# A change to a kernel

A Trainium2 kernel in Tile. Each change is traced through the code before it is run; then its result is given, and at the end why.

## The inputs

From the reference program:

~~~python
D_MODEL = 1024
BATCH = 1
SEQ = 1024
DEPTH = 1
D_CONV = D_MODEL // 2
D_POOL = D_MODEL // 2
D_SC = D_MODEL // 2
CONV_A_K = 31
SC_K = 3
POOL_WINDOWS = (2, 4, 8, 16)
N_POOL_GROUPS = len(POOL_WINDOWS)
POOL_GROUP_DIM = D_POOL // N_POOL_GROUPS
POOL_OUT_DIM = D_MODEL // N_POOL_GROUPS
MAX_WINDOW = max(POOL_WINDOWS)
N_BRANCH = 3
PROJ_SPLITS = (D_CONV, 2 * D_CONV, 2 * D_CONV + D_POOL, 2 * D_CONV + D_POOL + D_SC,
               2 * D_CONV + D_POOL + 2 * D_SC, 2 * D_CONV + D_POOL + 3 * D_SC)
D_IN_PROJ = 2 * D_CONV + D_POOL + 3 * D_SC + N_BRANCH * D_MODEL
N_MEM = 256
XATTN_HEADS = 4
XATTN_HEAD_DIM = D_MODEL // XATTN_HEADS
MOE_GROUPS = 4
EXPERTS_PER_GROUP = 4
N_EXPERTS = MOE_GROUPS * EXPERTS_PER_GROUP
EXPERT_TOP_K = 2
D_EXPERT = D_MODEL // 4
EPS = 1e-6
kernel_name = "hybrid_gated_conv_pool_shortconv_hiermoe"
~~~

The reference program's inputs, by name, type and shape:

~~~text
x: float32 [1, 1024, 1024]
mem: float32 [1, 256, 1024]
norm_mix_g: float32 [1, 1024]
w_in: float32 [1, 1024, 6144]
conv_a_w: float32 [1, 31, 512]
conv_a_b: float32 [1, 512]
ln_a_g: float32 [1, 512]
ln_a_b: float32 [1, 512]
w_a_out: float32 [1, 512, 1024]
w_pool_grp: float32 [1, 4, 128, 256]
pool_scale: float32 [1, 1024]
conv_c_w: float32 [1, 3, 512]
w_c_out: float32 [1, 512, 1024]
w_o: float32 [1, 1024, 1024]
norm_x_g: float32 [1, 1024]
norm_mem_g: float32 [1, 1024]
w_xq: float32 [1, 1024, 1024]
w_xkv: float32 [1, 1024, 2048]
w_xo: float32 [1, 1024, 1024]
norm_ffn_g: float32 [1, 1024]
w_rg: float32 [1, 1024, 4]
b_rg: float32 [1, 4]
w_re: float32 [1, 1024, 16]
b_re: float32 [1, 16]
w_e_gate: float32 [1, 16, 1024, 256]
w_e_up: float32 [1, 16, 1024, 256]
w_e_down: float32 [1, 16, 256, 1024]
norm_f_g: float32 [1024]
~~~

## The kernel

This version passes the check below. Parts that the changes do not touch are left out, as marked.

~~~python
from contextlib import ExitStack
import concourse.bass as bass
import concourse.tile as tile
from concourse import mybir
from concourse.bass import ds
from concourse.masks import make_identity
from concourse._compat import with_exitstack
F32 = mybir.dt.float32
F32R = mybir.dt.float32r
I32 = mybir.dt.int32
AF = mybir.ActivationFunctionType
OP = mybir.AluOpType
AX = mybir.AxisListType
PSUM = bass.MemoryType.PSUM
DRAM = bass.MemoryType.DRAM
P = 128
D = 1024
S = 1024
KD = D // P
NT = S // P
NMEM = 256
NH = 4
NE = 16
# ... lines 24 to 27 left out
BIG = 1e30
YBLK = NE * P
NBLK = S // P
CW = {}
_off = 0
for _n, _w in (("conv_w", 4 * TAPS), ("conv_b", 4), ("ln_g", 4), ("ln_b", 4), ("pool_s", 8),
               ("conv_c", 12), ("gx", 8), ("gf", 8), ("cinv", 64)):
# ... lines 35 to 37 left out
class Split:
    def __init__(self, hi, lo):
        self.hi = hi
        self.lo = lo
    def __getitem__(self, i):
        return Split(self.hi[i], self.lo[i])
def mm3(nc, outs, lhs, rhs, first, last):
    for o, r in zip(outs, rhs):
        nc.tensor.matmul(o, lhsT=lhs.hi, rhs=r.hi, start=first, stop=False)
    for o, r in zip(outs, rhs):
        nc.tensor.matmul(o, lhsT=lhs.hi, rhs=r.lo, start=False, stop=False)
    for o, r in zip(outs, rhs):
        nc.tensor.matmul(o, lhsT=lhs.lo, rhs=r.hi, start=False, stop=last)
class Stream:
    def __init__(self, nc, raw_pool, raw_tag, rings, items, queue):
        self.nc = nc
        self.raw_pool = raw_pool
# ... lines 55 to 60 stand in the diff
        self.got = {}
        self.n_dma = 0
        self.n_split = 0
    def load_to(self, n):
        n = min(n, len(self.items))
        while self.n_dma < n:
            i = self.n_dma
            src = self.items[i][0]
            r = self.raw_pool.tile([P, D], F32, tag=self.raw_tag, bufs=self.raw_bufs, name=f"raw{i}")
            r = r[:, :src.shape[1]]
            self.queue.dma_start(r, src)
            self.raw[i] = r
            self.n_dma += 1
    def split_to(self, n):
        n = min(n, len(self.items))
        self.load_to(n)
# ... lines 77 to 83 stand in the diff
            w = raw.shape[1]
            hi = hi[:, :w]
            lo = lo[:, :w]
            g = self.items[i][1]
            if g is None:
                nc.scalar.copy(hi, raw)
                nc.vector.tensor_tensor(lo, raw, hi.bitcast(F32), op=OP.subtract)
            else:
                nc.scalar.activation(hi, raw, AF.Copy, scale=g)
                nc.vector.scalar_tensor_tensor(lo, raw, g, hi.bitcast(F32), op0=OP.mult, op1=OP.subtract)
            self.got[i] = Split(hi, lo)
            self.n_split += 1
    def get(self, i):
        self.split_to(i + 1)
        return self.got[i]
@with_exitstack
def kernel_body(ctx: ExitStack, tc: tile.TileContext, x, mem, rows, cols, w_in, w_ac,
                             w_pool, w_o, w_qT, w_kv, w_xo, w_r, b_r, w_e, out, dump=None):
    nc = tc.nc
    ctx.enter_context(tc.manual_schedule())
    pe, act, dve, pool_e = nc.tensor, nc.scalar, nc.vector, nc.gpsimd
    dram = ctx.enter_context(tc.tile_pool(name="dram", bufs=1, space=DRAM))
    a_d = dram.tile([KD, P, D], F32, name="a_d")
# ... lines 107 to 112 stand in the diff
    sm = ctx.enter_context(tc.tile_pool(name="sm", bufs=2, space=PSUM))
    small = ctx.enter_context(tc.tile_pool(name="small", bufs=3))
    def acc_tile(name):
        t = acc.tile([P, D], F32, tag="acc", name=name)
        return t
    def halves(ap):
# ... lines 119 to 123 left out
    def col(name, i=0):
        c = CW[name] + i
        return colt[:, c:c + 1]
    def rstd_of(ss, name):
        v = small.tile([P, 1], F32, tag="v", name=f"v_{name}")
        l = small.tile([P, 1], F32, tag="l", name=f"l_{name}")
        y = small.tile([P, 1], F32, tag="y", name=f"y_{name}")
        q = small.tile([P, 1], F32, tag="q", name=f"q_{name}")
        r = small.tile([P, 1], F32, tag="r", name=f"r_{name}")
        dve.tensor_scalar(v, ss, 1.0 / D, EPS, op0=OP.mult, op1=OP.add)
        act.activation(y, v, AF.Sqrt)
        dve.reciprocal(y, y)
        dve.scalar_tensor_tensor(q, y, v, y, op0=OP.mult, op1=OP.mult)
        dve.tensor_scalar(q, q, -0.5, 1.5, op0=OP.mult, op1=OP.add)
        dve.tensor_tensor(r, q, y, op=OP.mult)
        return r
    def sumsq(src, junk, name):
        ss = small.tile([P, 1], F32, tag="ss", name=f"ss_{name}")
        act.activation(junk, src, AF.Square, accum_out=ss)
        return ss
    def transposes(src, name, n=8):
        ps = acc_tile(f"tr_{name}")
        for k in range(n):
            pe.transpose(ps[:, k * P:(k + 1) * P], src[:, k * P:(k + 1) * P], ident)
        return ps
    def split_into(dst, src):
        act.copy(dst.hi, src)
        dve.tensor_tensor(dst.lo, src, dst.hi.bitcast(F32), op=OP.subtract)
    def k8(ap):
        return ap.rearrange("p (k c) -> p k c", k=8)
    mix = ExitStack()
    hpool = mix.enter_context(tc.tile_pool(name="hpool", bufs=1, reuse_waits="tile"))
    hT = Split(hpool.tile([P, KD, S], F32R, name="hTh"), hpool.tile([P, KD, S], F32R, name="hTl"))
    wpool = mix.enter_context(tc.tile_pool(name="wpool", bufs=3, reuse_waits="tile"))
    pre = ExitStack()
    pp = pre.enter_context(tc.tile_pool(name="pp", bufs=1, reuse_waits="tile"))
    memT = Split(pp.tile([P, KD, NMEM], F32R, name="memTh"), pp.tile([P, KD, NMEM], F32R, name="memTl"))
    kT = Split(pp.tile([P, KD, NMEM], F32R, name="kTh"), pp.tile([P, KD, NMEM], F32R, name="kTl"))
    vT = Split(pp.tile([P, KD, NMEM], F32R, name="vTh"), pp.tile([P, KD, NMEM], F32R, name="vTl"))
    g_mem = pp.tile([P, D], F32, name="g_mem")
    g_mix = pp.tile([P, D], F32, name="g_mix")
    xr = {}
    def load_rows(key, src):
        t = pp.tile([P, D], F32, tag="xr", bufs=3, name=f"xr_{key}")
        xr[key] = t
        return t, src
    for i in range(2):
        t, s = load_rows(f"m{i}", mem[i * P:(i + 1) * P, :])
        nc.sync.dma_start(t, s)
    items = [(w_kv[i], None) for i in range(16)] + [(w_qT[i], None) for i in range(8)] \
        + [(w_xo[i], None) for i in range(8)]
    st = Stream(nc, wpool, "raw", [(wpool, "wh", "wl", 3), (pp, "w2h", "w2l", 2)], items, nc.sync)
    make_identity(nc, ident)
    pool_e.dma_start(g_mem, rows[0:1, :].to_broadcast([P, D]))
    pool_e.dma_start(g_mix, rows[1:2, :].to_broadcast([P, D]))
    pool_e.dma_start(colt, cols)
    dve.memset(onesm, 1.0 / 512)
    dve.memset(epst, EPS)
    st.load_to(2)
    xn_of = {}
    def prep_square(key):
        xn = pp.tile([P, D], F32, tag="xn", bufs=2, name=f"xn_{key}")
        xn_of[key] = (xn, sumsq(xr[key], xn, key))
    def prep_scale(key, g):
        xn, ss = xn_of[key]
        dve.scalar_tensor_tensor(xn, xr[key], rstd_of(ss, key), g, op0=OP.mult, op1=OP.mult)
    def prep_tr(key):
        xn, _ = xn_of[key]
        xn_of[key] = transposes(xn, key)
    def prep_ev(key, dst):
        split_into(dst, k8(xn_of.pop(key)))
    def x_load(i):
        t, s = load_rows(i, x[i * P:(i + 1) * P, :])
        pool_e.dma_start(t, s)
# ... lines 198 to 201 left out
    st.split_to(1)
# ... lines 203 to 207 left out
    st.split_to(2)
    st.load_to(4)
    x_load(1)
    xparts = []
    for i in range(NT):
        def part0(i=i):
            if i + 2 < NT:
# ... lines 215 to 220 left out
    def xstep():
        if xparts:
            xparts.pop(0)()
    for c in range(16):
        st.load_to(c + 4)
        st.split_to(c + 3)
# ... lines 227 to 230 left out
        for k in range(KD):
            mm3(nc, [o], w[:, k * P:(k + 1) * P], [memT[:, k, :]], k == 0, k == KD - 1)
        xstep()
        if c % 4 == 3:
            dst = (kT if c < 8 else vT)[:, (c % 8) - 3:(c % 8) + 1, :]
            split_into(dst, ps.rearrange("p (f m) -> p f m", f=4))
    for h in range(NH):
        st.load_to(16 + 2 * h + 5)
        w = [st.get(16 + 2 * h), st.get(16 + 2 * h + 1)]
        st.split_to(16 + 2 * h + 3)
        for g in range(2):
            ps = acc_tile(f"A{h}_{g}")
# ... lines 243 to 246 left out
            ev = pp.tile([P, 4, NMEM], F32, tag="ev", bufs=2, name=f"Aev{h}_{g}")
            xstep()
            act.copy(ev, ps.rearrange("p (i m) -> p i m", i=4))
            nc.sync.dma_start(a_d[4 * g:4 * g + 4, :, h * NMEM:(h + 1) * NMEM].rearrange("i p m -> p i m"), ev)
            if g == 0:
                st.split_to(16 + 2 * h + 4)
    mst_items = []
    W_ITEM = {}
    def add_item(key, ap):
        W_ITEM[key] = len(mst_items)
        mst_items.append((ap, None))
# ... lines 258 to 280 left out
    for j in range(KD):
        h, mt = divmod(j, 2)
        w = [st.get(24 + 2 * h), st.get(24 + 2 * h + 1)]
        if mt == 0:
            st.load_to(24 + 2 * h + 5)
            st.split_to(24 + 2 * h + 3)
        else:
            st.split_to(24 + 2 * h + 4)
        if j == 6:
            mst.load_to(1)
        if j == 7:
            mst.load_to(2)
            mst.split_to(1)
        ps = acc_tile(f"VW{j}")
# ... lines 295 to 297 left out
        ev = pp.tile([P, D], F32, tag="ev", bufs=2, name=f"VWev{j}")
        xstep()
        act.copy(ev, ps)
        nc.sync.dma_start(vw_d[j], ev)
    while xparts:
        xstep()
    pre.close()
    if dump:
        dump("hTh", hT.hi.bitcast(F32))
        dump("hTl", hT.lo.bitcast(F32))
    mg_pool = ctx.enter_context(tc.tile_pool(name="mg", bufs=1, side="right", reuse_waits="tile"))
    merged = mg_pool.tile([P, KD, S], F32, name="merged")
    apool = ExitStack()
    ap_ = apool.enter_context(tc.tile_pool(name="convp", bufs=1, side="right", reuse_waits="tile"))
    mp = mix.enter_context(tc.tile_pool(name="mp", bufs=1, reuse_waits="tile"))
# ... lines 313 to 318 stand in the diff
            if fillers:
                fillers.pop(0)()
    conv = [ap_.tile([P, S], F32, name=f"conv{i}") for i in range(4)]
    def queue_conv(i, glu):
        def tap0():
            dve.tensor_scalar(conv[i], glu[:, 0:S], col("conv_w", i * TAPS), col("conv_b", i),
                              op0=OP.mult, op1=OP.add)
        fillers.append(tap0)
        for k in range(1, TAPS):
            fillers.append(lambda k=k: dve.scalar_tensor_tensor(
                conv[i], glu[:, k:k + S], col("conv_w", i * TAPS + k), conv[i], op0=OP.mult, op1=OP.add))
    steps = []
    def proj(key, ev, nfill):
        def mm():
            w = mst.get(W_ITEM[key])
            ps = acc_tile(f"ps_{key[1]}")
            for k in range(KD):
                mm3(nc, halves(ps), w[:, k * P:(k + 1) * P],
                    [hT[:, k, 0:512], hT[:, k, 512:1024]], k == 0, k == KD - 1)
            return ps
        steps.append((W_ITEM[key], mm, ev, nfill))
    sig = {}
    def ev_sig(key):
        def f(ps):
            t = tmp_tile(f"sig{key}")
# ... lines 344 to 346 left out
    def stage_a(i):
        proj(("in", T_AG + i), ev_sig(("a", i)), 5)
        def ev(ps):
            glu = ap_.tile([P, PADA + S], F32, tag="glu", bufs=2, name=f"glu{i}")
            pool_e.memset(glu[:, 0:PADA], 0.0)
            dve.tensor_tensor(glu[:, PADA:PADA + S], ps, sig.pop(("a", i)), op=OP.mult)
            queue_conv(i, glu)
        proj(("in", T_AV + i), ev, 5)
    def stage_p(g):
        w = 2 << g
        bh = mp.tile([P, S], F32R, tag="bh", bufs=4, name=f"ph{g}")
        bl = mp.tile([P, S], F32R, tag="bl", bufs=4, name=f"pl{g}")
        pooled = Split(bh, bl)
        def ev_u(ps):
            u = tmp_tile(f"u{g}", D + PADP)
            pool_e.memset(u[:, 0:PADP], 0.0)
# ... lines 363 to 366 left out
            while sh < w:
                nx = tmp_tile(f"s{g}_{sh}", D + PADP)
                dve.tensor_tensor(nx[:, lo + sh:], s[:, lo + sh:], s[:, lo:D + PADP - sh], op=OP.add)
# ... lines 370 to 372 left out
            r = tmp_tile(f"pool{g}")
            dve.scalar_tensor_tensor(r, s[:, PADP:], 1.0 / w, u[:, PADP:], op0=OP.mult, op1=OP.subtract)
            c0 = CW["cinv"] + g * 16
            dve.tensor_tensor(r[:, 0:16], s[:, PADP:PADP + 16], colt[:, c0:c0 + 16], op=OP.mult)
            dve.tensor_tensor(r[:, 0:16], r[:, 0:16], u[:, PADP:PADP + 16], op=OP.subtract)
# ... lines 378 to 381 left out
        for q in range(2):
# ... lines 383 to 388 left out
            def ev(ps, j=j):
                dve.scalar_tensor_tensor(merged[:, j, :], ps, col("pool_s", j), sig.pop(("p", j)),
                                         op0=OP.mult, op1=OP.mult)
            steps.append((W_ITEM[("pool", g)], mm, ev, 0))
    cbr = []
    def stage_c1(i):
        loc = {}
        def ev_x(ps):
            t = tmp_tile(f"cx{i}")
            act.copy(t, ps)
            loc["x"] = t
        def ev_c(ps):
            p = tmp_tile(f"cp{i}", 2 + S)
            pool_e.memset(p[:, 0:2], 0.0)
            dve.tensor_tensor(p[:, 2:2 + S], ps, loc["x"], op=OP.mult)
            c = tmp_tile(f"cc{i}")
# ... lines 405 to 411 left out
            b = Split(mp.tile([P, S], F32R, tag="bh", bufs=4, name=f"cbh{i}"),
                      mp.tile([P, S], F32R, tag="bl", bufs=4, name=f"cbl{i}"))
# ... lines 414 to 418 left out
    def stage_out(br, tg, j, bvec):
# ... lines 420 to 427 left out
        def ev(ps):
# ... lines 429 to 433 left out
    def ln_queue():
# ... lines 435 to 447 left out
        def f_cen(i, h):
            sl = conv[i][:, h * 512:(h + 1) * 512]
            dve.tensor_tensor(sl, sl, loc["mean", h], op=OP.subtract)
        def f_sq(i):
            q = tmp_tile(f"lnsq{i}")
# ... lines 453 to 455 left out
            else:
                dve.tensor_tensor(loc["t"], loc["t"], q, op=OP.add)
        def f_rstd(h):
            var = loc["var", h]
            if h == 0:
                loc["y"] = tmp_tile("lny")
            y = loc["y"][:, h * 512:(h + 1) * 512]
            act.activation(y, var, AF.Sqrt, bias=epst)
            dve.reciprocal(y, y)
        def f_newton(h):
            var = loc["var", h]
            if h == 0:
                loc["q"] = tmp_tile("lnq")
            y = loc["y"][:, h * 512:(h + 1) * 512]
            q = loc["q"][:, h * 512:(h + 1) * 512]
            dve.scalar_tensor_tensor(q, var, EPS, y, op0=OP.add, op1=OP.mult)
            dve.tensor_tensor(q, q, y, op=OP.mult)
            dve.tensor_scalar(q, q, -0.5, 1.5, op0=OP.mult, op1=OP.add)
# ... lines 474 to 476 left out
        def f_silu():
            for i in range(4):
                act.activation(conv[i], conv[i], AF.Silu, scale=col("ln_g", i), bias=col("ln_b", i))
        fillers.append(f_sum)
        fillers.append(lambda: f_add(2))
        fillers.append(lambda: f_add(3))
        for h in range(2):
            fillers.append(lambda h=h: f_red(h, "mean"))
        for i in range(4):
            for h in range(2):
                fillers.append(lambda i=i, h=h: f_cen(i, h))
        for i in range(4):
            fillers.append(lambda i=i: f_sq(i))
        for h in range(2):
            fillers.append(lambda h=h: f_red(h, "var"))
        fillers.append(lambda: (f_rstd(0), f_rstd(1)))
        for h in range(2):
            fillers.append(lambda h=h: f_newton(h))
        for i in range(4):
            fillers.append(lambda i=i: f_z(i))
        fillers.append(f_silu)
# ... lines 498 to 509 left out
    def split_s():
        fill(len(fillers))
        for i in range(4):
            b = Split(mp.tile([P, S], F32R, tag="bh", bufs=4, name=f"sh{i}"),
                      mp.tile([P, S], F32R, tag="bl", bufs=4, name=f"sl{i}"))
            split_into(b, conv[i])
            sbr.append(b)
    a_items = [(w_o[k], None) for k in range(KD)] + [(a_d[k], col("gx", k)) for k in range(KD)] \
        + [(vw_d[k], None) for k in range(KD)] + [(w_e[e, q], None) for e in range(NE) for q in range(6)]
    for n, (wi, mm, ev, nf) in enumerate(steps):
# ... lines 520 to 522 left out
        if n == s_at + 1:
            split_s()
            apool.close()
            w0p = ctx.enter_context(tc.tile_pool(name="w0p", bufs=1, side="right", reuse_waits="tile"))
            ast = Stream(nc, wpool, "raw", [(w0p, "wh3", "wl3", 3)], a_items, nc.sync)
        if n in (s_at + 6, s_at + 9, s_at + 12):
            ast.split_to((n - s_at) // 3 - 1)
        ahead = max(s[0] for s in steps[:n + 3])
        mst.load_to(ahead + 2)
        mst.split_to(ahead + 1)
        ps = mm()
        fill(nf)
        ev(ps)
# ... lines 536 to 590 stand in the diff
    def act_split(name):
        return Split(atp.tile([P, KD, P], F32R, tag="ah", bufs=2, name=f"ah{name}"),
                     atp.tile([P, KD, P], F32R, tag="al", bufs=2, name=f"al{name}"))
    def slot(t):
        return merged[:, :, t * P:(t + 1) * P]
    live = {}
    def post_norm(ps, t, key):
        dve.tensor_tensor(x1[:, t, :], ps, x1[:, t, :], op=OP.add)
        xn = row_tile(f"xn{key}{t}")
        ss = sumsq(x1[:, t, :], xn, f"{key}{t}")
        return xn, rstd_of(ss, f"{key}{t}")
    def post_w(ps, t):
        xn, r = post_norm(ps, t, "w")
        dve.tensor_scalar(xn, x1[:, t, :], r, None, op0=OP.mult)
        live["w", t] = xn
    def tr_back(key, t):
        ps = transposes(live.pop((key, t)), f"{key}{t}")
        act.copy(slot(t), k8(ps))
    def post_s(ps, t):
        sc = 1.0 / 16.0
        mx = sml.tile([P, NH], F32, tag="mx", name=f"mx{t}")
        sums = sml.tile([P, NH], F32, tag="sums", name=f"sums{t}")
        pr = row_tile(f"pr{t}")
        dve.tensor_reduce(mx, ps.rearrange("p (h m) -> p h m", h=NH), axis=AX.X, op=OP.max)
        dve.tensor_scalar(mx, mx, -sc, None, op0=OP.mult)
        for h in range(NH):
            sl = slice(h * NMEM, (h + 1) * NMEM)
            act.activation(pr[:, sl], ps[:, sl], AF.Exp, scale=sc, bias=mx[:, h:h + 1],
                           accum_out=sums[:, h:h + 1])
        dve.reciprocal(sums, sums)
        for h in range(NH):
            sl = slice(h * NMEM, (h + 1) * NMEM)
            dve.tensor_scalar(pr[:, sl], pr[:, sl], sums[:, h:h + 1], None, op0=OP.mult)
        live["s", t] = pr
# ... lines 625 to 630 stand in the diff
        q = sml.tile([P, NE], F32, tag="fm", name=f"fm_{name}")
        qm = sml.tile([P, 1], F32, tag="fmm", name=f"fmm_{name}")
        dve.tensor_reduce(mx, vals, axis=AX.X, op=OP.max)
        dve.scalar_tensor_tensor(q[:, :n], vals, mx, desc[:, :n], op0=OP.is_equal, op1=OP.mult)
        dve.tensor_reduce(qm, q[:, :n], axis=AX.X, op=OP.max)
        dve.tensor_scalar(sel, q[:, :n], qm, None, op0=OP.is_equal)
    def v_tr(t):
        ps = transposes(x1[:, t, :], f"v{t}")
        tT = row_tile(f"tT{t}")
        act.copy(tT, ps)
        live["vt", t] = tT
    def v_logits(t):
        tT = live.pop(("vt", t))
        pr = sm.tile([P, 512], F32, tag="sm", name=f"rt{t}")
        for k in range(KD):
# ... lines 646 to 653 stand in the diff
        mlf = ml.rearrange("p g e -> p (g e)")
# ... lines 655 to 675 stand in the diff
            dve.tensor_scalar(si, s[:, t, :], rowid[:, k, t:t + 1], None, op0=OP.mult)
            ohs.append((oh, si))
        live["oh", t] = ohs
    def v_slots(t):
        ohs = live.pop(("oh", t))
        pi = sm.tile([P, 512], F32, tag="sm", name=f"pi{t}")
        for b in range(2):
            for k, (oh, si) in enumerate(ohs):
                pe.matmul(pi[:, b * NE:(b + 1) * NE], lhsT=oh[:, b * P:(b + 1) * P], rhs=si, start=k == 0, stop=k == 1)
        dve.tensor_tensor(idxf.rearrange("p b e -> p (b e)"), idxf.rearrange("p b e -> p (b e)"),
                          pi[:, 0:2 * NE], op=OP.add)
    posts = [post_w, post_s, post_v]
    mids = {}
    for t in range(NT):
        mids[t + 1, 1] = [lambda t=t: tr_back("w", t)]
        mids[8 + t + 1, 1] = [lambda t=t: tr_back("s", t)]
    for t in range(NT):
        g = 16 + t
        for key, f in (((g + 1, 0), v_tr), ((g + 1, 1), v_logits), ((g + 2, 0), v_rank), ((g + 2, 1), v_slots)):
            mids.setdefault(key, []).append(lambda t=t, f=f: f(t))
    def mid(g, h):
        for f in mids.get((g, h), []):
            f()
    splits = {}
    def act_split_of(g):
# ... lines 701 to 706 stand in the diff
        stage, t = divmod(g, 8)
        a = splits.pop(g)
        ps = acc_tile(f"at{g}")
        w = [ast.get(stage * 8 + k) for k in range(KD)]
        act_split_of(g + 1)
        for k in range(KD):
            mm3(nc, halves(ps), a[:, k, :], halves(w[k]), k == 0, k == KD - 1)
# ... lines 714 to 727 stand in the diff
    v_slots(6)
    v_rank(7)
# ... lines 730 to 765 stand in the diff
    def gather(e, b):
        dst = mslot("x")
# ... lines 768 to 773 stand in the diff
    def x_ev(ps, dst, h):
        split_into(dst[:, 4 * h:4 * h + 4, :], k8(ps)[:, 4 * h:4 * h + 4, :])
    def gate_up(xs, w, name):
        ps = sm.tile([P, 512], F32, tag="sm", name=f"gu{name}")
        for k in range(KD):
            c0 = (k % 2) * 512
# ... lines 780 to 786 stand in the diff
    def act_tr0(sg, name):
        ps = sm.tile([P, 512], F32, tag="sm", name=f"at{name}")
        for f in range(2):
# ... lines 790 to 797 stand in the diff
        for f in range(2):
            mm3(nc, [ps[:, h * 512:(h + 1) * 512]], aT[:, f * P:(f + 1) * P],
                [w[4 + f][:, h * 512:(h + 1) * 512]], f == 0, f == 1)
    def y_out(ps, rows_i):
        ys = mslot("y")
# ... lines 803 to 811 stand in the diff
        dve.tensor_reduce(gv, e4, axis=AX.X, op=OP.add)
        dve.tensor_tensor(m2, m2, m1, op=OP.subtract)
# ... lines 814 to 866 stand in the diff
            pa1 = act_tr0(sg1, f"b{e}")
            down(yps, aT, w, 1)
            aT1 = act_tr1(pa1, f"b{e}")
            yp1 = acc_tile(f"yb{e}")
            down(yp1, aT1, w, 0)
            down(yp1, aT1, w, 1)
            y_out(yp1, rowi[:, 1, e:e + 1])
        with cmp.Else():
# ... lines 875 to 907 stand in the diff
    v = {n: np.asarray(a) for n, a in inputs.items()}
    def col_tiles(w, k):
        return w.reshape(k, P, w.shape[1] // P, P).transpose(2, 1, 0, 3).reshape(-1, P, k * P)
    def chan(w, n):
        return w.reshape(n, P).T
    def taps(w):
# ... lines 914 to 921 left out
    a["rows"] = np.stack([v["norm_mem_g"][0], v["norm_mix_g"][0], v["norm_ffn_g"][0], v["norm_f_g"]])
    a["cols"] = np.concatenate([
        taps(v["conv_a_w"][0]), chan(v["conv_a_b"][0], 4), chan(v["ln_a_g"][0], 4), chan(v["ln_a_b"][0], 4),
        chan(v["pool_scale"][0], 8), taps(v["conv_c_w"][0]), chan(v["norm_x_g"][0], 8), chan(v["norm_ffn_g"][0], 8),
        np.broadcast_to(cinv.reshape(1, 64), (P, 64))], axis=1)
    a["w_in"] = col_tiles(v["w_in"][0], KD)
    a["w_ac"] = np.stack([col_tiles(v[n][0], 4).reshape(4, 2, P, 512).transpose(0, 2, 1, 3).reshape(4, P, D)
                          for n in ("w_a_out", "w_c_out")])
    a["w_pool"] = v["w_pool_grp"][0]
    a["w_o"] = v["w_o"][0].reshape(KD, P, D)
    a["w_qT"] = v["w_xq"][0].T.reshape(KD, P, D)
    a["w_kv"] = col_tiles(v["w_xkv"][0], KD)
    a["w_xo"] = v["w_xo"][0].reshape(KD, P, D)
    a["w_r"] = np.concatenate([v["w_rg"][0], v["w_re"][0]], axis=1).reshape(KD, P, 20).transpose(1, 0, 2)
    a["b_r"] = np.concatenate([v["b_rg"], v["b_re"]], axis=1)
    gu = np.stack([v["w_e_gate"][0], v["w_e_up"][0]], axis=2).reshape(NE, 4, 2, P, 512)
    gu = gu.transpose(0, 1, 3, 2, 4).reshape(NE, 4, P, D)
    a["w_e"] = np.concatenate([gu, v["w_e_down"][0].reshape(NE, 2, P, D)], axis=1)
    return {n: np.ascontiguousarray(a[n]) for n in _ARGS}
def kernel(**inputs):
# ... lines 942 to 946 left out
    for name, a in _layout(inputs).items():
        arrays[f"in_{name}_dram"] = a
        args.append(nc.dram_tensor(f"in_{name}_dram", a.shape, mybir.dt.from_np(a.dtype), kind="ExternalInput").ap())
    args.append(nc.dram_tensor("out_0_dram", (S, D), F32, kind="ExternalOutput").ap())
# ... lines 951 to 953 left out
    return np.asarray(r.results[0]["out_0_dram"]).reshape(1, S, D)
~~~

## The check

Each version is built for the chip and then run in the instruction-level simulator with its race detector on. The run must end, and the outputs must be finite and agree with the reference within bounds. A version can fail by a data race, a semaphore race, a deadlock, NaN or inf, wrong values, a read of memory that it has not written, or a refusal by the build. The simulator fills memory that was never written with NaN and refuses most reads of bytes that still belong to an earlier tile. Tile gives a tile its slot at its first write; tiles of one tag take their slots in the order in which the code first writes them, while other ready work may be reordered; a deadlock over slots is found when the kernel is built.

## Change 1, to the kernel above

~~~diff
--- before.py
+++ after.py
@@ -55,6 +55,7 @@
         self.raw_tag = raw_tag
         self.raw_bufs = 3
         self.rings = rings
+        self.rings_of = lambda i: self.rings[i % len(self.rings)]
         self.items = items
         self.queue = queue
         self.raw = {}
@@ -77,7 +78,7 @@
         nc = self.nc
         while self.n_split < n:
             i = self.n_split
-            pool, th, tl, nb = self.rings[i % len(self.rings)]
+            pool, th, tl, nb = self.rings_of(i)
             hi = pool.tile([P, D], F32R, tag=th, bufs=nb, name=f"wh{i}")
             lo = pool.tile([P, D], F32R, tag=tl, bufs=nb, name=f"wl{i}")
             raw = self.raw.pop(i)
@@ -107,6 +108,8 @@
     vw_d = dram.tile([KD, P, D], F32, name="vw_d")
     t_d = dram.tile([S, D], F32, name="t_d")
     y_d = dram.tile([2 * S + P, D], F32, name="y_d")
+    x2_d = dram.tile([S, D], F32, name="x2_d")
+    tab_d = dram.tile([S, 4], F32, name="tab_d")
     idx_d = dram.tile([NE * (NBLK - 2), P], I32, name="idx_d")
     const = ctx.enter_context(tc.tile_pool(name="const", bufs=1))
     acc = ctx.enter_context(tc.tile_pool(name="acc", bufs=3, space=PSUM))
@@ -313,6 +316,10 @@
     def tmp_tile(name, w=D):
         t = mp.tile([P, D + PADP], F32, tag="tmp", bufs=4, name=name)
         return t[:, :w]
+    zt = tmp_tile("zt")
+    pool_e.memset(zt, 0.0)
+    for n in range(2 * S // P + 1):
+        pool_e.dma_start(y_d[n * P:(n + 1) * P, :], zt)
     fillers = []
     def fill(n):
         for _ in range(n):
@@ -536,55 +543,70 @@
     if dump:
         dump("merged", merged)
     mix.close()
-    xpool = ctx.enter_context(tc.tile_pool(name="xpool", bufs=1, reuse_waits="tile"))
+    rp = ctx.enter_context(tc.tile_pool(name="rp", bufs=1, reuse_waits="tile"))
+    att = ExitStack()
+    xpool = att.enter_context(tc.tile_pool(name="xpool", bufs=1, reuse_waits="tile"))
     x1 = xpool.tile([P, NT, D], F32, name="x1")
-    grow = xpool.tile([P, D], F32, tag="grow", name="grow")
+    sml = att.enter_context(tc.tile_pool(name="sml", bufs=2, reuse_waits="tile"))
+    atp = att.enter_context(tc.tile_pool(name="atp", bufs=1, reuse_waits="tile"))
+    ringp = ctx.enter_context(tc.tile_pool(name="ringp", bufs=1, side="right", reuse_waits="tile"))
+    NB = 7
+    ring_a = (w0p, "wh3", "wl3", 3)
+    ring_b = (ringp, "wh7", "wl7", NB)
+    EW = 24
+    late_rings = [ring_b] * NB + [ring_a] * 3
+    def rings_of(i):
+        if i < EW:
+            return ring_a if i % 10 < 3 else ring_b
+        return late_rings[min((i - EW) % 12, 10)]
+    ast.rings_of = rings_of
+    ast.raw_pool = ringp
+    ast.raw_tag = "raw2"
+    ast.raw_bufs = 4
+    grow = xpool.tile([P, D], F32, name="grow")
     w_rt = xpool.tile([P, KD, 20], F32, name="w_rt")
     b_rt = xpool.tile([P, 20], F32, name="b_rt")
-    rp = ctx.enter_context(tc.tile_pool(name="rp", bufs=1, reuse_waits="tile"))
-    ringp = ctx.enter_context(tc.tile_pool(name="ringp", bufs=1, side="right", reuse_waits="tile"))
-    sml = ctx.enter_context(tc.tile_pool(name="sml", bufs=2, reuse_waits="tile"))
-    atp = ctx.enter_context(tc.tile_pool(name="atp", bufs=1, reuse_waits="tile"))
-    ast.rings = [ast.rings[0]] * 3 + [(ringp, "wh7", "wl7", 6)] * 6
-    ast.raw_pool = ringp
-    ast.raw_tag = "raw2"
-    ast.raw_bufs = 3
-    for t in range(NT):
-        pool_e.dma_start(x1[:, t, :], x[t * P:(t + 1) * P, :])
-    pool_e.dma_start(grow, rows[2:3, :].to_broadcast([P, D]))
-    pool_e.dma_start(w_rt, w_r)
-    pool_e.dma_start(b_rt, b_r.to_broadcast([P, 20]))
-    for k in range(KD):
-        dve.tensor_scalar(w_rt[:, k, :], w_rt[:, k, :], col("gf", k), None, op0=OP.mult)
-    iota256 = rp.tile([P, 256], F32, name="iota256")
-    pool_e.iota(iota256, pattern=[[1, 256]], base=0, channel_multiplier=0, allow_small_or_imprecise_dtypes=True)
-    desc = rp.tile([P, NE], F32, name="desc")
-    pool_e.iota(desc, pattern=[[-1, NE]], base=NE, channel_multiplier=0, allow_small_or_imprecise_dtypes=True)
+    iota256 = xpool.tile([P, 256], F32, name="iota256")
+    desc = xpool.tile([P, NE], F32, name="desc")
+    tri = xpool.tile([P, P], F32, name="tri")
     rowid = rp.tile([P, 2, NT], F32, name="rowid")
-    pool_e.iota(rowid, pattern=[[S, 2], [P, NT]], base=1, channel_multiplier=1, allow_small_or_imprecise_dtypes=True)
     dumpid = rp.tile([P, 1], F32, name="dumpid")
-    pool_e.iota(dumpid, pattern=[[0, 1]], base=2 * S + 1, channel_multiplier=1, allow_small_or_imprecise_dtypes=True)
-    tri = rp.tile([P, P], F32, name="tri")
-    pool_e.iota(tri, pattern=[[1, P]], base=0, channel_multiplier=-1, allow_small_or_imprecise_dtypes=True)
-    dve.tensor_scalar(tri, tri, 0.0, None, op0=OP.is_gt)
     ones = rp.tile([P, P], F32, name="ones")
-    dve.memset(ones, 1.0)
     lg = rp.tile([P, NT, 20], F32, name="lg")
     s1 = rp.tile([P, NT, NE], F32, name="s1")
     s2 = rp.tile([P, NT, NE], F32, name="s2")
-    rank = rp.tile([P, NT, NE], F32, name="rank")
+    gs = rp.tile([P, NT, 4], F32, name="gs")
+    rank = rp.tile([P, NT, 20], F32, name="rank")
     gm = rp.tile([P, NT], F32, name="gm")
     m1 = rp.tile([P, NT], F32, name="m1")
     m2 = rp.tile([P, NT], F32, name="m2")
     r12 = rp.tile([P, 2, NT], F32, name="r12")
-    msum = rp.tile([P, NE], F32, name="msum")
-    dve.memset(msum, 0.0)
+    msum = rp.tile([P, 20], F32, name="msum")
     idxf = rp.tile([P, 2, NE], F32, name="idxf")
-    dve.memset(idxf, 0.0)
     rowi = rp.tile([P, 2, NE], I32, name="rowi")
     toki = rp.tile([P, 2, NE], I32, name="toki")
-    cnt = rp.tile([P, NE], F32, name="cnt")
-    cnti = rp.tile([P, NE + 1], I32, name="cnti")
+    cnti = rp.tile([P, 20], I32, name="cnti")
+    cntf = rp.tile([P, 20], F32, name="cntf")
+    def x_again(t):
+        if t < NT:
+            pool_e.dma_start(x1[:, t, :], x[t * P:(t + 1) * P, :])
+    def routing_loads():
+        pool_e.dma_start(grow, rows[2:3, :].to_broadcast([P, D]))
+        pool_e.dma_start(w_rt, w_r)
+        pool_e.dma_start(b_rt, b_r.to_broadcast([P, 20]))
+        small_int = dict(allow_small_or_imprecise_dtypes=True)
+        pool_e.iota(iota256, pattern=[[1, 256]], base=0, channel_multiplier=0, **small_int)
+        pool_e.iota(desc, pattern=[[-1, NE]], base=NE, channel_multiplier=0, **small_int)
+        pool_e.iota(rowid, pattern=[[S, 2], [P, NT]], base=1, channel_multiplier=1, **small_int)
+        pool_e.iota(dumpid, pattern=[[0, 1]], base=2 * S + 1, channel_multiplier=1, **small_int)
+        pool_e.iota(tri, pattern=[[1, P]], base=0, channel_multiplier=-1, **small_int)
+    def routing_consts():
+        for k in range(KD):
+            dve.tensor_scalar(w_rt[:, k, :], w_rt[:, k, :], col("gf", k), None, op0=OP.mult)
+        dve.tensor_scalar(tri, tri, 0.0, None, op0=OP.is_gt)
+        dve.memset(ones, 1.0)
+        dve.memset(msum, 0.0)
+        dve.memset(idxf, 0.0)
     def row_tile(name):
         t = atp.tile([P, D], F32, tag="xn", bufs=3, name=name)
         return t
@@ -625,6 +647,7 @@
     def post_v(ps, t):
         xn, r = post_norm(ps, t, "v")
         dve.scalar_tensor_tensor(xn, x1[:, t, :], r, grow, op0=OP.mult, op1=OP.mult)
+        pool_e.dma_start(x2_d[t * P:(t + 1) * P, :], x1[:, t, :])
         pool_e.dma_start(t_d[t * P:(t + 1) * P, :], xn)
         live["v", t] = r
     def first_max(vals, n, sel, mx, name):
@@ -646,8 +669,8 @@
             pe.matmul(pr[:, 0:20], lhsT=tT[:, k * P:(k + 1) * P], rhs=w_rt[:, k, :], start=k == 0, stop=k == KD - 1)
         dve.scalar_tensor_tensor(lg[:, t, :], pr[:, 0:20], live.pop(("v", t)), b_rt, op0=OP.mult, op1=OP.add)
         gsel = sml.tile([P, 4], F32, tag="gsel", name=f"gsel{t}")
-        first_max(lg[:, t, 0:4], 4, gsel, gm[:, t:t + 1], f"g{t}")
-        dve.tensor_scalar(gsel, gsel, -1.0, BIG, op0=OP.add, op1=OP.mult)
+        first_max(lg[:, t, 0:4], 4, gs[:, t, :], gm[:, t:t + 1], f"g{t}")
+        dve.tensor_scalar(gsel, gs[:, t, :], -1.0, BIG, op0=OP.add, op1=OP.mult)
         ml = sml.tile([P, 4, 4], F32, tag="ml", name=f"ml{t}")
         dve.tensor_tensor(ml, lg[:, t, 4:20].rearrange("p (g e) -> p g e", g=4),
                           gsel[:, :, None].to_broadcast([P, 4, 4]), op=OP.add)
@@ -655,21 +678,22 @@
         first_max(mlf, NE, s1[:, t, :], m1[:, t:t + 1], f"a{t}")
         dve.scalar_tensor_tensor(mlf, s1[:, t, :], -2.0 * BIG, mlf, op0=OP.mult, op1=OP.add)
         first_max(mlf, NE, s2[:, t, :], m2[:, t:t + 1], f"b{t}")
-        both = sml.tile([P, NE], F32, tag="both", name=f"both{t}")
-        dve.tensor_tensor(both, s1[:, t, :], s2[:, t, :], op=OP.add)
+        both = sml.tile([P, 20], F32, tag="both", name=f"both{t}")
+        dve.tensor_tensor(both[:, 0:NE], s1[:, t, :], s2[:, t, :], op=OP.add)
+        dve.tensor_copy(both[:, NE:20], gs[:, t, :])
         live["both", t] = both
     def v_rank(t):
         both = live.pop(("both", t))
         prk = sm.tile([P, 512], F32, tag="sm", name=f"rk{t}")
-        pe.matmul(prk[:, 0:NE], lhsT=ones, rhs=msum, start=True, stop=False)
-        pe.matmul(prk[:, 0:NE], lhsT=tri, rhs=both, start=False, stop=True)
-        dve.tensor_copy(rank[:, t, :], prk[:, 0:NE])
+        pe.matmul(prk[:, 0:20], lhsT=ones, rhs=msum, start=True, stop=False)
+        pe.matmul(prk[:, 0:20], lhsT=tri, rhs=both, start=False, stop=True)
+        dve.tensor_copy(rank[:, t, :], prk[:, 0:20])
         dve.tensor_tensor(msum, msum, both, op=OP.add)
         junk = sml.tile([P, NE], F32, tag="junk", name=f"junk{t}")
         ohs = []
         for k, s in ((0, s1), (1, s2)):
             r = r12[:, k, t:t + 1]
-            dve.scalar_tensor_tensor(junk, s[:, t, :], 1.0, rank[:, t, :], op0=OP.mult, op1=OP.mult, accum_out=r)
+            dve.scalar_tensor_tensor(junk, s[:, t, :], 1.0, rank[:, t, 0:NE], op0=OP.mult, op1=OP.mult, accum_out=r)
             oh = atp.tile([P, 256], F32, tag="oh", bufs=2, name=f"oh{k}_{t}")
             dve.tensor_scalar(oh, iota256, r, None, op0=OP.is_equal)
             si = sml.tile([P, NE], F32, tag=f"si{k}", name=f"si{k}_{t}")
@@ -701,6 +725,8 @@
         if g < 24:
             splits[g] = act_split(f"g{g}")
             split_into(splits[g], slot(g % 8))
+    x_again(0)
+    x_again(1)
     act_split_of(0)
     ast.split_to(8)
     for g in range(24):
@@ -714,14 +740,17 @@
             if k == 3:
                 mid(g, 0)
         mid(g, 1)
+        x_again(g + 2)
+        if g == 8:
+            routing_loads()
+        if g == 10:
+            routing_consts()
         if t == 0:
-            ast.split_to(stage * 8 + 9)
-            ast.load_to(stage * 8 + 12)
+            ast.split_to(stage * 8 + 10)
+            ast.load_to(stage * 8 + 14)
         if t == 7:
             ast.split_to(stage * 8 + 16)
         posts[stage](ps, t)
-        if dump and g == 7:
-            dump("x1", x1)
     v_tr(7)
     v_rank(6)
     v_logits(7)
@@ -730,36 +759,32 @@
     v_slots(7)
     if dump:
         dump("x2", x1)
+    att.close()
+    ET = mybir.EngineType
+    CALC = [ET.PE, ET.Activation, ET.DVE]
+    CALC_P = CALC + [ET.Pool]
+    mo = ctx.enter_context(tc.tile_pool(name="mo", bufs=1, reuse_waits="tile"))
+    ring_c = (mo, "wh2", "wl2", 12 - 3 - NB)
+    late_rings.append(ring_c)
     def slot_rows(src, rows_i, toks_i, n, name):
-        e = sml.tile([P, n], F32, tag="se", bufs=1, name=f"se{name}")
-        g = sml.tile([P, n], F32, tag="sg2", bufs=1, name=f"sg{name}")
+        e = mo.tile([P, n], F32, tag="se", name=f"se{name}")
+        g = mo.tile([P, n], F32, tag="sg2", name=f"sg{name}")
         dve.tensor_scalar(e, src, 0.0, dumpid, op0=OP.is_equal, op1=OP.mult)
         dve.scalar_tensor_tensor(e, src, -1.0, e, op0=OP.add, op1=OP.add)
-        dve.tensor_copy(rows_i, e)
         dve.tensor_scalar(g, e, float(S), -float(S), op0=OP.is_ge, op1=OP.mult)
         dve.tensor_tensor(g, g, e, op=OP.add)
+        dve.tensor_copy(rows_i, e)
         dve.tensor_scalar(e, g, float(S), None, op0=OP.is_lt)
-        dve.tensor_tensor(g, g, e, op=OP.mult)
-        dve.tensor_copy(toks_i, g)
+        dve.tensor_tensor(toks_i, g, e, op=OP.mult)
     def flat(ap):
         return ap.rearrange("p b e -> p (b e)")
     slot_rows(flat(idxf), flat(rowi), flat(toki), 2 * NE, "m")
     pc = sm.tile([P, 512], F32, tag="sm", name="pc")
-    pe.matmul(pc[:, 0:NE], lhsT=ones, rhs=msum, start=True, stop=True)
-    dve.tensor_copy(cnti[:, 0:NE], pc[:, 0:NE])
-    cmax = sml.tile([P, 1], F32, tag="cmax", name="cmax")
-    dve.tensor_reduce(cmax, pc[:, 0:NE], axis=AX.X, op=OP.max)
-    dve.tensor_copy(cnti[:, NE:NE + 1], cmax)
-    pool_e.dma_start(grow, rows[3:4, :].to_broadcast([P, D]))
-    if dump:
-        dump("rowi", rowi)
-        dump("cnti", cnti)
-        dump("rank", rank)
-        dump("s1", s1)
-        dump("s2", s2)
-    mslots = {"x": 0, "y": 0}
+    pe.matmul(pc[:, 0:20], lhsT=ones, rhs=msum, start=True, stop=True)
+    mslots = {"x": 0, "y": 0, "f": 0}
     def mslot(kind):
-        i = mslots[kind] % 4 + (0 if kind == "x" else 4)
+        n, base = {"x": (3, 0), "y": (2, 3), "f": (3, 5)}[kind]
+        i = mslots[kind] % n + base
         mslots[kind] += 1
         return merged[:, i, :]
     xg = {}
@@ -768,6 +793,14 @@
         pool_e.indirect_dma_start(out=dst, out_offset=None, in_=t_d[:, :],
                                   in_offset=bass.IndirectOffsetOnAxis(ap=toki[:, b, e:e + 1], axis=0))
         xg[e, b] = dst
+    def count_of(e, engines):
+        return nc.values_load(cnti[0:1, e:e + 1], engines=engines, min_val=0, max_val=S)
+    gather(0, 0)
+    dve.tensor_copy(cntf, pc[:, 0:20])
+    dve.tensor_copy(cnti, cntf)
+    def xs_tile(name):
+        return Split(mo.tile([P, KD, P], F32R, tag="xh", bufs=3, name=f"xh{name}"),
+                     mo.tile([P, KD, P], F32R, tag="xl", bufs=3, name=f"xl{name}"))
     def x_tr(src, ps, ks):
         for k in ks:
             pe.transpose(ps[:, k * P:(k + 1) * P], src[:, k * P:(k + 1) * P], ident)
@@ -780,7 +813,7 @@
             mm3(nc, [ps], xs[:, k, :], [w[k // 2][:, c0:c0 + 512]], k == 0, k == KD - 1)
         return ps
     def act_of(ps, name):
-        sg = atp.tile([P, 256], F32, tag="sg", bufs=2, name=f"sg{name}")
+        sg = mo.tile([P, 256], F32, tag="sg", bufs=2, name=f"sg{name}")
         act.activation(sg, ps[:, 0:256], AF.Silu)
         dve.tensor_tensor(sg, sg, ps[:, 256:512], op=OP.mult)
         return sg
@@ -790,8 +823,8 @@
             pe.transpose(ps[:, f * P:(f + 1) * P], sg[:, f * P:(f + 1) * P], ident)
         return ps
     def act_tr1(ps, name):
-        aT = Split(atp.tile([P, 2 * P], F32R, tag="aTh", bufs=2, name=f"aTh{name}"),
-                   atp.tile([P, 2 * P], F32R, tag="aTl", bufs=2, name=f"aTl{name}"))
+        aT = Split(mo.tile([P, 2 * P], F32R, tag="aTh", bufs=2, name=f"aTh{name}"),
+                   mo.tile([P, 2 * P], F32R, tag="aTl", bufs=2, name=f"aTl{name}"))
         split_into(aT, ps[:, 0:2 * P])
         return aT
     def down(ps, aT, w, h):
@@ -803,9 +836,33 @@
         act.copy(ys, ps)
         pool_e.indirect_dma_start(out=y_d[:, :], out_offset=bass.IndirectOffsetOnAxis(ap=rows_i, axis=0),
                                   in_=ys, in_offset=None)
-    EW = 24
-    def late_weights():
-        e4 = sml.tile([P, NT, 4], F32, tag="e4", bufs=1, name="e4")
+    grow2 = mo.tile([P, D], F32, name="grow2")
+    tab = mo.tile([P, NT, 4], F32, name="tab")
+    stab = mo.tile([P, NT, 4], F32, name="stab")
+    posf = mo.tile([P, NT], F32, name="posf")
+    posi = mo.tile([P, NT], I32, name="posi")
+    cum = mo.tile([P, 5], F32, name="cum")
+    flagf = mo.tile([P, 4, NT], F32, name="flagf")
+    flagi = mo.tile([P, 4, NT], I32, name="flagi")
+    e4 = mo.tile([P, NT, 4], F32, name="e4")
+    gv = mo.tile([P, NT], F32, name="gv")
+    q_end = mo.tile([P, NT], F32, name="q_end")
+    def order_a():
+        pool_e.iota(q_end, pattern=[[P, NT]], base=P, channel_multiplier=0, allow_small_or_imprecise_dtypes=True)
+        pool_e.dma_start(grow2, rows[3:4, :].to_broadcast([P, D]))
+        dve.memset(cum[:, 0:1], 0.0)
+        for g in range(4):
+            dve.tensor_tensor(cum[:, g + 1:g + 2], cum[:, g:g + 1], cntf[:, NE + g:NE + g + 1], op=OP.add)
+        dve.tensor_tensor(e4, rank[:, :, NE:20], cum[:, None, 0:4].to_broadcast([P, NT, 4]), op=OP.add)
+        dve.tensor_tensor(e4, e4, gs, op=OP.mult)
+        dve.tensor_reduce(posf, e4, axis=AX.X, op=OP.add)
+        dve.tensor_copy(posi, posf)
+        for g in range(4):
+            dve.tensor_scalar(flagf[:, g, :], q_end, cum[:, g + 1:g + 2], None, op0=OP.is_le)
+    def order_b():
+        for g in range(3, 0, -1):
+            dve.tensor_tensor(flagf[:, g, :], flagf[:, g, :], flagf[:, g - 1, :], op=OP.subtract)
+        dve.tensor_copy(flagi, flagf)
         for t in range(NT):
             dve.tensor_scalar(e4[:, t, :], lg[:, t, 0:4], gm[:, t:t + 1], None, op0=OP.subtract)
         act.activation(e4, e4, AF.Exp)
@@ -814,53 +871,88 @@
         act.activation(m2, m2, AF.Exp)
         dve.tensor_scalar(m1, m2, 1.0, None, op0=OP.add)
         dve.tensor_tensor(gv, gv, m1, op=OP.mult)
-        dve.reciprocal(wts[:, 0, :], gv)
-        dve.tensor_tensor(wts[:, 1, :], wts[:, 0, :], m2, op=OP.mult)
-    gv = rp.tile([P, NT], F32, name="gv")
-    wts = rp.tile([P, 2, NT], F32, name="wts")
-    ET = mybir.EngineType
-    gate_eng = [ET.PE, ET.Activation, ET.DVE]
-    def count_of(e, engines):
-        return nc.values_load(cnti[0:1, e:e + 1], engines=engines, min_val=0, max_val=S)
-    gather(0, 0)
+        dve.reciprocal(gv, gv)
+        dve.tensor_copy(tab[:, :, 2], gv)
+        dve.tensor_tensor(tab[:, :, 3], gv, m2, op=OP.mult)
+        dve.tensor_scalar(tab[:, :, 0:2].bitcast(I32), rowid.rearrange("p k t -> p t k"), -1.0, None, op0=OP.add)
+        for t in range(NT):
+            pool_e.indirect_dma_start(out=tab_d[:, :],
+                                      out_offset=bass.IndirectOffsetOnAxis(ap=posi[:, t:t + 1], axis=0),
+                                      in_=tab[:, t, :], in_offset=None)
+        pool_e.dma_start(stab, tab_d.rearrange("(q p) c -> p q c", p=P))
+    fin = {}
+    def flag_of(g, q, engines):
+        return nc.values_load(flagi[0:1, g, q:q + 1], engines=engines, min_val=0, max_val=1)
+    def fin_gather(g, q):
+        n = fin.setdefault("n", 0)
+        fin["n"] += 1
+        if n % 2:
+            bufs = [mo.tile([P, D], F32, tag=f"fb{i}", name=f"fb{i}_{g}_{q}") for i in range(3)]
+        else:
+            bufs = [mslot("f") for i in range(3)]
+        with tc.If(flag_of(g, q, [ET.Pool]) > 0):
+            for dst, src, c in ((bufs[0], x2_d, 0), (bufs[1], y_d, 0), (bufs[2], y_d, 1)):
+                pool_e.indirect_dma_start(
+                    out=dst, out_offset=None, in_=src[:, :],
+                    in_offset=bass.IndirectOffsetOnAxis(ap=stab[:, q, c:c + 1].bitcast(I32), axis=0))
+        fin[g, q] = bufs
+    def fin_combine(g, q):
+        xq, y1, y2 = fin.pop((g, q))
+        with tc.If(flag_of(g, q, [ET.Activation, ET.DVE, ET.Pool]) > 0):
+            dve.scalar_tensor_tensor(xq, y1, stab[:, q, 2:3], xq, op0=OP.mult, op1=OP.add)
+            dve.scalar_tensor_tensor(xq, y2, stab[:, q, 3:4], xq, op0=OP.mult, op1=OP.add)
+            ss = sumsq(xq, y1, f"f{g}_{q}")
+            dve.scalar_tensor_tensor(y2, xq, rstd_of(ss, f"f{g}_{q}"), grow2, op0=OP.mult, op1=OP.mult)
+            pool_e.indirect_dma_start(out=out[:, :], out_offset=bass.IndirectOffsetOnAxis(
+                ap=stab[:, q, 0:1].bitcast(I32), axis=0), in_=y2, in_offset=None)
+    def fin_tasks(g):
+        todo = [lambda: fin_gather(g, 0)]
+        for q in range(NT):
+            if q + 1 < NT:
+                todo.append(lambda q=q: fin_gather(g, q + 1))
+            todo.append(lambda q=q: fin_combine(g, q))
+        return todo
     with tc.If(count_of(0, [ET.Pool]) > P):
         gather(0, 1)
-    xs0 = act_split("e0")
+    xs0 = xs_tile("0")
     ps = acc_tile("xe0")
     for h in range(2):
         x_tr(xg[0, 0], ps, range(4 * h, 4 * h + 4))
         x_ev(ps, xs0, h)
+    side = [order_a, order_b]
     for e in range(NE):
         w = [ast.get(EW + 6 * e + q) for q in range(6)]
         if e + 1 < NE:
             gather(e + 1, 0)
-        xs1 = Split(atp.tile([P, KD, P], F32R, tag="bh", bufs=1, name=f"bh{e}"),
-                    atp.tile([P, KD, P], F32R, tag="bl", bufs=1, name=f"bl{e}"))
-        with tc.If(count_of(e, gate_eng) > P):
+        xs1 = xs_tile(f"b{e}")
+        with tc.If(count_of(e, CALC) > P):
             xp1 = acc_tile(f"xb{e}")
             for h in range(2):
                 x_tr(xg[e, 1], xp1, range(4 * h, 4 * h + 4))
                 x_ev(xp1, xs1, h)
         gu = gate_up(xs0, w, f"{e}")
+        ast.split_to(EW + 6 * e + 9)
         sg = act_of(gu, f"{e}")
         if e + 1 < NE:
             with tc.If(count_of(e + 1, [ET.Pool]) > P):
                 gather(e + 1, 1)
             xps = acc_tile(f"xe{e + 1}")
-            xs0 = act_split(f"e{e + 1}")
+            xs0 = xs_tile(f"{e + 1}")
             x_tr(xg[e + 1, 0], xps, range(4))
             x_ev(xps, xs0, 0)
-        ps = act_tr0(sg, f"{e}")
+        pa = act_tr0(sg, f"{e}")
         if e + 1 < NE:
             x_tr(xg[e + 1, 0], xps, range(4, 8))
-        aT = act_tr1(ps, f"{e}")
+        aT = act_tr1(pa, f"{e}")
         if e + 1 < NE:
             x_ev(xps, xs0, 1)
-        if e == 0:
-            late_weights()
-        ast.split_to(EW + 6 * e + 9)
+        ast.split_to(EW + 6 * e + 12)
+        ast.load_to(EW + 6 * e + 18)
+        for _ in range(4 if e > 1 else 1):
+            if side:
+                side.pop(0)()
         yps = acc_tile(f"y{e}")
-        with tc.If(count_of(e, gate_eng + [ET.Pool]) > P) as cmp:
+        with tc.If(count_of(e, CALC_P) > P) as cmp:
             gu1 = gate_up(xs1, w, f"b{e}")
             sg1 = act_of(gu1, f"b{e}")
             down(yps, aT, w, 0)
@@ -875,33 +967,10 @@
             down(yps, aT, w, 0)
             down(yps, aT, w, 1)
         y_out(yps, rowi[:, 0, e:e + 1])
-        ast.split_to(EW + 6 * e + 12)
-        ast.load_to(EW + 6 * e + 15)
-    ys = {}
-    def y_load(t):
-        for k in range(2):
-            yt = mslot("xy"[k])
-            nc.sync.dma_start(yt, y_d[k * S + t * P:k * S + (t + 1) * P, :])
-            ys[t, k] = yt
-    outs = {}
-    def fin_a(t):
-        for k in range(2):
-            dve.scalar_tensor_tensor(x1[:, t, :], ys[t, k], wts[:, k, t:t + 1], x1[:, t, :], op0=OP.mult, op1=OP.add)
-        if t + 4 < NT:
-            y_load(t + 4)
-        xn = row_tile(f"o{t}")
-        outs[t] = (xn, sumsq(x1[:, t, :], xn, f"o{t}"))
-    def fin_b(t):
-        xn, ss = outs[t]
-        dve.scalar_tensor_tensor(xn, x1[:, t, :], rstd_of(ss, f"o{t}"), grow, op0=OP.mult, op1=OP.mult)
-        act.dma_start(out[t * P:(t + 1) * P, :], xn)
-    for t in range(4):
-        y_load(t)
-    for t in range(NT):
-        fin_a(t)
-        if t:
-            fin_b(t - 1)
-    fin_b(NT - 1)
+        if e % 4 == 3:
+            side += fin_tasks(e // 4)
+    while side:
+        side.pop(0)()
 _ARGS = ["x", "mem", "rows", "cols", "w_in", "w_ac", "w_pool", "w_o", "w_qT", "w_kv", "w_xo", "w_r", "b_r", "w_e"]
 def _layout(inputs):
     import numpy as np
~~~

### Trace

1. The diff, hunk by hunk.
- `Stream`: `rings_of` replaces the modulo choice of ring.
- DRAM: `x2_d` [1024,4·256] and `tab_d` [1024,4] are added.
- `zt` in tag `tmp`: zero fill of `y_d`, 17 blocks.
- Pools: `att` holds `xpool`, `sml`, `atp`; `ringp` has 7 hi/lo pairs and 4 raws; `rank`, `msum`, `cnti` widen to 20 columns.
- Loads of x and the routing constants move into the g loop.
- `post_v` stores x1 to `x2_d`; `v_logits` and `v_rank` carry group selections.
- `mo` opens after `att.close()`, with `ring_c` and new x, y and f slots of `merged`.
- `order_a`, `order_b`, and the `fin_*` tasks, conditional on `flagi`, replace the old tail.
- Expert loop: splits move, and `load_to` goes to `EW + 6 * e + 18`.

2. `zt`. `pool_e.memset(zt, 0.0)` writes 1024 columns, and the 17 DMAs read exactly those. Rows 0 to 2175 equal `2 * S + P`, so every row of `y_d` has bytes before a scatter. Both tiles are tracked, so the slot of `zt` frees after the DMAs.

3. Ring rotation before the experts. Items 0, 1, 2 were split into `w0p`, and `i % 10 < 3` agrees. `split_to(8)` puts 3 to 7 in ring_b. At g=0 items 8 and 9 take its last two slots. At g=7, 10 to 12 reuse 0 to 2 and 13 to 15 reuse 3 to 5, whose last matmuls stand before that call. At g=15, 18 follows 8 and 23 follows 13. At g=23, 26 to 30 follow 16 to 19 and 23, and 31 follows 20. No stage evicts a weight it still needs later.

4. Does `late_rings` index past its end? Up to item 31 the index is at most 7 of ten entries. `late_rings.append(ring_c)` precedes item 34, the first with index 10, and index 11 is clipped to 10. Seven, three and two slots make twelve, two experts. At e=1 the split of items 36 to 41 takes the places of items 24 to 29, expert 0. No index fault.

5. Raw tiles. After `split_to(EW + 6*e + 12)`, `load_to(EW + 6*e + 18)` asks for six raws, at e=0 items 36 to 41, with `raw_bufs = 4`. Can 40 and 41 stop the build? They need the slots of 36 and 37, whose readers are the splits at e=1 in `split_to(EW + 6*1 + 9)`. Those splits run on ACT and DVE. Their hi/lo slots come from expert 0, whose readers are earlier. Nothing between them needs items 40 or 41: expert 1 uses 30 to 35, already split. The later DMAs sit on `nc.sync`, which appears in no `engines` list of the Ifs, and every other SP DMA is a later raw.

6. The same oversubscription within straight code occurs in `split_to(8)`: five loads are written before the first split, with four slots. There the fourth slot's reuse needs a split written later, so the per-engine order lets it resolve. Step 5 differs in that Ifs lie between; whether the build carries an SP DMA past an If is not shown. The dependency graph itself has no cycle.

7. Space. Right side: merged 32 KiB, w0p 24, ringp 56+16, total 128 KiB; earlier 116. Left during attention: x1 and grow 36, iota256, tri, desc, w_rt and b_rt about 2.3, atp 12+16+2, rp about 4, the rest about 3; near 75. The older left was near 90, with sg, aT and bh/bl in atp, so the sum falls by about 3 KiB. `mo`: 16 for ring_c, 24 for xh/xl, 12 for fb, 4 for grow2, 6 for sg and aT, about 1 small; near 64, under the 70 that `att` gives back. It fits.

8. Moved x1 loads. `x_again(0)` and `x_again(1)` precede the loop; g=0 loads 2, g=5 loads 7, and later calls do nothing. `post_w` at g=t therefore reads a filled row. `routing_loads` at g=8 and `routing_consts` at g=10 precede `post_v` at 16, `v_logits` at 17 and `v_rank` at 18.

9. Ordering of tokens. `tri` is 1 where j>p, so `rank` counts strictly earlier tokens, and columns 16 to 19 count by group. `pc` totals through `ones` on every partition. `cum` begins at 0, so `cum[g] + rank` is a permutation of 0 to 1023. `flagf[:, g, :]` is 1 when `q_end` ≤ `cum[g+1]`; q_end runs 128 to 1024. The subtraction goes 3, 2, 1, leaving each earlier flag unmodified, so each q has one flag in all, within the 0 to 1 of `values_load`.

10. `tab`. `rowid` − 1 gives t·128+p and 1024 more, stored as I32 through the bitcast; columns 2 and 3 hold 1/gv and m2/gv. All four are written before the scatters. Eight scatters fill all 1024 rows of `tab_d` before `stab` loads; all are tile accesses, so that DMA waits on completion, which the Trainium skill's DMA page requires because queue order alone does not order them.

11. Slots of `merged`. x rotates 0,1,2: (0,0), (0,1), (1,0), then (1,1) on slot 0 whose transposes are earlier. (2,0) takes slot 1 after the If that read (0,1). y uses 3 and 4, f uses 5 to 7. `fin_gather` for q=2 takes the f slots after `fin_combine` for q=0; odd q use `fb`, with q=3 after combine 1. `xh` holds xs0, b0, xs1; b1 takes the slot of xs0, read by gate_up of e=0.

12. Conditional use. A gather and its combine test the same flag, so nothing skipped is read. Group g's tasks are queued after e=4g+3; e=4 to 7 pop 16, the group holds 15. A block with flag g holds only tokens of groups up to g, so both y rows are written. The scatters to `out` name disjoint rows over the run and together cover all 1024.

13. Operands. GpSimd touches only SBUF and DRAM; `cntf` leaves PSUM by DVE. Indirect DMAs go through Pool, where the Trainium skill's DMA page puts them. Destination rows are unique: `posi` is a permutation, and dump rows are 2048+p.

14. Weighing. The riskiest new access is the fifth and sixth raw DMA of step 5; the free ACT and DVE splits at e+1 and an SP queue outside every If close the cycle. A build deadlock there remains possible but is not forced by the printed lines. The rest closes, so a pass is forecast, with a slot deadlock as the main alternative.

Verdict before the run: it passes the check (chance of passing: 66 in 100).

### Result

The version passed the check.

## Why change 1 passed

A near version deadlocked:

~~~text
DeadlockException: Deadlock detected!
Tile raw37_7753 (needed by I-7754, InstDMACopy from kernel.py::72) is waiting for a slot of tag 'raw2' of pool 'ringp' (bufs=4); all of that tag's slots are held by raw33_7733, raw34_7735, raw35_7737, raw36_7751.
Tile wh33_7739 (needed by I-7741, InstTensorCopy from kernel.py::90) is waiting for a slot of tag 'wh7' of pool 'ringp' (bufs=7); all of that tag's slots are held by wh24_6464, wh25_6468, wh26_7438, wh27_7442, wh28_7446, wh29_7450, wh32_7690.
If the tiles on a line above must be live at the same time, raise bufs= for their tag or give some of them another tag.
  line 1015, in kernel: with tile.TileContext(nc) as tc:
~~~

From that version to this one (the hunks that bear on the fault; 6 others are left out):

~~~diff
--- before.py
+++ after.py
@@ -555,5 +554,11 @@
     ring_a = (w0p, "wh3", "wl3", 3)
     ring_b = (ringp, "wh7", "wl7", NB)
-    ast.rings = [ring_a] * 3 + [ring_b] * NB
+    EW = 24
+    late_rings = [ring_b] * NB + [ring_a] * 3
+    def rings_of(i):
+        if i < EW:
+            return ring_a if i % 10 < 3 else ring_b
+        return late_rings[min((i - EW) % 12, 10)]
+    ast.rings_of = rings_of
     ast.raw_pool = ringp
     ast.raw_tag = "raw2"
@@ -762,6 +766,5 @@
     mo = ctx.enter_context(tc.tile_pool(name="mo", bufs=1, reuse_waits="tile"))
     ring_c = (mo, "wh2", "wl2", 12 - 3 - NB)
-    ast.rings_of = lambda i: ([ring_a] * 3 + [ring_b] * NB + [ring_c] * 2)[(i - EW) % 12]
-    raw_m = {"n": 0}
+    late_rings.append(ring_c)
     def slot_rows(src, rows_i, toks_i, n, name):
         e = mo.tile([P, n], F32, tag="se", name=f"se{name}")
~~~

The place most likely to break is the weight slot of item 33. `ast.split_to(EW + 6 * e + 12)` at e=0 is written before the If whose `gate_up(xs1, w, ...)` and `down` read expert 0's weights. Item 33 must therefore not need a slot held by items 24 to 29.

`late_rings = [ring_b] * NB + [ring_a] * 3`, counted from `EW`, puts 24 to 30 in ring_b and 31 to 33 in ring_a. Items 31, 32 and 33 follow 20, 21 and 22, attention weights already used. 34 and 35 go to `ring_c`, appended before item 34. Items 36 to 41 follow 24 to 29 only at e=1.

The near version split items 24 to 31 by the old ten-entry rotation: 24 to 29 in ring_b, 30 and 31 in ring_a. Its new lambda then started a twelve-entry rotation at `EW`, which sent 32 and 33 to ring_b. The message shows this: wh33 waits for `wh7`, held by wh24 to wh29 and wh32. The raw37 line likely follows, since raw33 stays held until its split.

The deciding rules, a slot at first write and tiles of one tag in code order, come from the stated check; the holders come from the message. That the If stays behind the split on ACT and DVE is likely; no line names it.

On a chip. No chip run of this version is shown, and a pass in the simulator leaves that open.

The trace in hindsight. The forecast was right, but the deciding risk was only partly closed. Step 3 stops at item 31 and step 4 resumes at 34 and 36; no step gives the slots of 32 and 33, which follow 21 and 22. The sums in step 4 hold.

Step 12, "the group holds 15": `fin_tasks` makes 8 gathers and 8 combines, 16, and e=4 to 7 pop 16. Step 6, "the fourth slot's reuse": items 3 to 6 fill four slots, and the fifth load, item 7, reuses item 3's slot.

Step 14 ranked the raw loads as the riskiest; the near run blocks on wh33. The pass settles the doubt in steps 5 and 6: raws 40 and 41 do not block the build. Step 6 left the builder's treatment of Ifs open.

To carry over. When a slot rotation for streamed weights changes between phases, place each item by hand across the switch, including those already split, and check that no new split needs a slot whose last reader is written after it, here in a later If.
